# A change to a kernel

A Trainium2 kernel in Tile. Each change is traced through the code before it is run; then its result is given, and at the end why.

## The inputs

From the reference program:

~~~python
D_MODEL = 1024
BATCH = 1
SEQ = 256
DEPTH = 1
MEM_LEN = 256
CHUNK = 64
ML_HEADS = 4
ML_DV = D_MODEL // ML_HEADS
ML_DQK = ML_DV // 2
ML_QK_W = ML_HEADS * ML_DQK
ML_V_W = ML_HEADS * ML_DV
GDN_DK = 128
GDN_DV = 128
GDN_QK_HEADS = D_MODEL // GDN_DK
GDN_V_HEADS = 2 * GDN_QK_HEADS
GDN_QK_W = GDN_QK_HEADS * GDN_DK
GDN_V_W = GDN_V_HEADS * GDN_DV
GDN_CONV_CH = 2 * GDN_QK_W + GDN_V_W
CONV_K = 4
XA_HEADS = 4
XA_DH = D_MODEL // XA_HEADS
N_EXPERTS = 32
TOP_K = 4
D_EXPERT = D_MODEL
SWIGLU_LIMIT = 7.0
SWIGLU_ALPHA = 1.702
MOE_BLOCK = 256
DN_ALPHA = (2 * DEPTH) ** 0.25
DN_BETA = (8 * DEPTH) ** -0.25
LN_EPS = 1e-5
RMS_EPS = 1e-6
IN_SPLITS = (ML_QK_W, ML_QK_W, ML_V_W, ML_V_W, 2 * ML_HEADS,
             GDN_CONV_CH, GDN_V_W, GDN_V_HEADS, GDN_V_HEADS, D_MODEL, D_MODEL)
IN_W = sum(IN_SPLITS)
kernel_name = 'hybrid_mlstm_gdn_xattn_moe_deepnorm'
~~~

The reference program's inputs, by name, type and shape:

~~~text
x: float32 [1, 256, 1024]
mem: float32 [1, 256, 1024]
ln_in_g: float32 [1024]
ln_in_b: float32 [1024]
w_in: float32 [1, 1024, 11304]
ml_gate_bias: float32 [1, 8]
ml_norm_g: float32 [1, 1024]
gdn_conv_w: float32 [1, 4, 4096]
gdn_a_log: float32 [1, 16]
gdn_dt_bias: float32 [1, 16]
gdn_norm_g: float32 [1, 128]
w_branch_ml: float32 [1, 1024, 1024]
w_branch_gdn: float32 [1, 2048, 1024]
w_mix_out: float32 [1, 1024, 1024]
ln1_g: float32 [1, 1024]
ln1_b: float32 [1, 1024]
xa_wq: float32 [1, 1024, 1024]
xa_wk: float32 [1, 1024, 1024]
xa_wv: float32 [1, 1024, 1024]
xa_wo: float32 [1, 1024, 1024]
ln2_g: float32 [1, 1024]
ln2_b: float32 [1, 1024]
w_router: float32 [1, 1024, 32]
b_router: float32 [1, 32]
w_gu: float32 [1, 32, 1024, 2048]
b_gu: float32 [1, 32, 2048]
w_dn: float32 [1, 32, 1024, 1024]
b_dn: float32 [1, 32, 1024]
ln3_g: float32 [1, 1024]
ln3_b: float32 [1, 1024]
~~~

## The kernel

This version passes the check below. Parts that the changes do not touch are left out, as marked.

~~~python
from contextlib import ExitStack
import concourse.bass as bass
import concourse.tile as tile
from concourse import mybir
from concourse._compat import with_exitstack
F32 = mybir.dt.float32
F32R = mybir.dt.float32r
BF16 = mybir.dt.bfloat16
I32 = mybir.dt.int32
U32 = mybir.dt.uint32
AF = mybir.ActivationFunctionType
OP = mybir.AluOpType
AX = mybir.AxisListType
PSUM = bass.MemoryType.PSUM
DRAM = bass.MemoryType.DRAM
S = 256
D = 1024
KT = 8
CH = 64
NCH = S // CH
HQ = 8
# ... lines 22 to 53 left out
        self.first, self.last, self.evac, self.before, self.after = first, last, evac, before, after
        self.ps, self.half_evac = None, None
@with_exitstack
def tile_layer(ctx: ExitStack, tc: tile.TileContext, A, out, stop=None):
# ... lines 58 to 67 left out
    sm = ctx.enter_context(tc.tile_pool(name="small", bufs=2))
# ... lines 69 to 75 left out
    mk_pool = lctx.enter_context(tc.tile_pool(name="mix_small", bufs=1))
    def ps_proj(name):
        return psum.tile([128, 512], F32, name=name, tag="pp", bufs=3)
    def ps_misc(name):
        return psum.tile([128, 512], F32, name=name, tag="pt", bufs=5)
    def a1(shape, dt, name):
        return act1.tile(shape, dt, name=name, tag="a1")
    def a2(shape, dt, name):
        return act2.tile(shape, dt, name=name, tag="a2")
# ... lines 85 to 92 left out
    def load(b, by_cols=False):
        b.raw = wpool.tile([128, KT, 256], F32, name="w_raw", tag="w_raw", bufs=2)
        b.hi, b.lo = [], []
        for c in range(2 if by_cols else 0):
            cs = slice(c * 128, (c + 1) * 128)
# ... lines 98 to 103 left out
    def split_part(b, c):
# ... lines 105 to 110 left out
        nc.scalar.copy(hi, raw)
# ... lines 112 to 114 left out
    def half(b, c, ks=None):
        xh, xl = b.x
        if b.ps is None:
            if b.last and not b.half_evac:
                b.ps = ps_proj("ps_proj").rearrange("p (c t) -> p c t", c=2)
            else:
                b.ps = [ps_proj("ps_proj0")[:, :256], ps_misc("ps_proj1")[:, :256]]
        cs = slice(c * 128, (c + 1) * 128)
        o = b.ps[c] if isinstance(b.ps, list) else b.ps[:, c]
        for k in ks or range(KT):
            st, sp = b.first and k == 0, b.last and k == KT - 1
            if b.tm:
                wh, wl = b.hi[k // 4][:, k % 4], b.lo[k // 4][:, k % 4]
                nc.tensor.matmul(o, xh[:, k, cs], wh, start=st, stop=False, skip_group_check=True)
                nc.tensor.matmul(o, xh[:, k, cs], wl, start=False, stop=False, skip_group_check=True)
                nc.tensor.matmul(o, xl[:, k, cs], wh, start=False, stop=sp, skip_group_check=True)
            else:
                wh, wl = b.hi[c][:, k], b.lo[c][:, k]
                nc.tensor.matmul(o, wh, xh[:, k], start=st, stop=False, skip_group_check=True)
# ... lines 134 to 141 left out
    def drain(g):
        if g in sides:
            for _ in g:
# ... lines 145 to 184 left out
    def evac_now(gen):
        for _ in gen:
            pass
    ident = const.tile([128, 128], F32, name="ident")
    imj = mk_pool.tile([128, 128], F32, name="imj")
# ... lines 190 to 205 left out
    def affine_col(dst, src, g, b, on_act):
        if on_act:
            nc.scalar.activation(dst, src, AF.Identity, bias=b, scale=g)
        else:
            nc.vector.tensor_scalar(dst, src, g, b, op0=OP.mult, op1=OP.add)
    def transpose_split(src, hi, lo, gb=None):
        for kp in range(KT // 2):
            ps = ps_misc("ps_tr").rearrange("p (k t) -> p k t", k=2)
            for t in range(2):
                for k in range(2):
                    nc.tensor.transpose(ps[:, k, t * 128:(t + 1) * 128],
                                        src[:, t, (2 * kp + k) * 128:(2 * kp + k + 1) * 128], ident)
            h = ps
            if gb is not None:
                h = t2([128, 2, S], "hT")
                for k in range(2):
                    c = 2 * kp + k
                    affine_col(h[:, k], ps[:, k], gb[:, c:c + 1], gb[:, 8 + c:9 + c], bool(k))
            nc.scalar.copy(hi[:, 2 * kp:2 * kp + 2], h)
            nc.vector.tensor_sub(lo[:, 2 * kp:2 * kp + 2], h, hi[:, 2 * kp:2 * kp + 2])
            yield
    def gen_affine(gb, g, b, n):
        bcast_row(gb[:, 0], g)
        bcast_row(gb[:, 1], b)
        for _ in range(n):
            yield
        for t in range(2):
            yield
            nc.vector.tensor_mul(hres[:, t], hres[:, t], gb[:, 0])
            yield
            nc.vector.tensor_add(hres[:, t], hres[:, t], gb[:, 1])
    def small_params():
        P = {}
        P["gb_r"] = t2([16, 128], "gb_r")
        for i, nm in enumerate(("ln_in_g", "ln_in_b")):
            nc.gpsimd.dma_start(P["gb_r"][8 * i:8 * i + 8], A[nm].rearrange("(k p) -> k p", p=128))
        rb = P["rb"] = mk_pool.tile([128, 2], F32, name="rb")
        nc.gpsimd.memset(rb, 0.0)
        def col(dst, ap, off, n, step):
            nc.gpsimd.dma_start(dst, bass.AP(tensor=ap.tensor, offset=ap.offset + off, ap=[[step, n], [1, 1]]))
        col(rb[0:4, 0:1], A["ml_gate_bias"], 0, 4, 1)
        col(rb[64:68, 0:1], A["ml_gate_bias"], 4, 4, 1)
        for par in range(2):
            col(rb[96 + 8 * par:104 + 8 * par, 0:1], A["gdn_dt_bias"], par, 8, 2)
            col(rb[96 + 8 * par:104 + 8 * par, 1:2], A["gdn_a_log"], par, 8, 2)
        P["smif"] = mk_pool.tile([128, KT, 8], F32, name="smif")
        P["sgab"] = mk_pool.tile([128, KT, 32], F32, name="sgab")
        nc.gpsimd.dma_start(P["smif"], w_in[:, MIF0:MIF0 + 8].rearrange("(k p) c -> p k c", p=128))
        nc.gpsimd.dma_start(P["sgab"], w_in[:, GA0:GA0 + 32].rearrange("(k p) c -> p k c", p=128))
        P["cw_r"] = t2([128, 128], "cw_r")
        nc.gpsimd.dma_start(P["cw_r"], A["gdn_conv_w"][0].rearrange("j (t c) -> (j t) c", c=128))
        P["ng_r"] = t2([9, 128], "ng_r")
        nc.gpsimd.dma_start(P["ng_r"][0:8], A["ml_norm_g"][0].rearrange("(t c) -> t c", c=128))
        nc.gpsimd.dma_start(P["ng_r"][8:9], A["gdn_norm_g"])
        return P
    P = small_params()
    wsm = a2([128, KT, 128], F32, "wsm")
    wsm_s = a2([128, 2, KT, 128], F32R, "wsm_s")
    wsm_hi, wsm_lo = wsm_s[:, 0], wsm_s[:, 1]
    nc.gpsimd.memset(wsm, 0.0)
    mask128 = mk_pool.tile([128, 128], F32, name="mask128")
    nc.vector.tensor_scalar(mask128, imj, 0.0, NEG, op0=OP.is_lt, op1=OP.mult)
    mask_t = mk_pool.tile([128, CH], F32, name="mask_t")
    mask_n = mk_pool.tile([128, CH], F32, name="mask_n")
    for par in range(2):
        q = slice(par * 64, par * 64 + 64)
# ... lines 272 to 285 stand in the diff
    nc.gpsimd.tensor_copy(wsm[:, :, 0:4], P["smif"][:, :, 0:4])
    nc.gpsimd.tensor_copy(wsm[:, :, 64:68], P["smif"][:, :, 4:8])
    gab = P["sgab"].rearrange("p k (w h two) -> p k w two h", w=2, two=2)
    for par in range(2):
        nc.gpsimd.tensor_copy(wsm[:, :, 96 + 8 * par:104 + 8 * par], gab[:, :, 0, par])
        nc.gpsimd.tensor_copy(wsm[:, :, 32 + 8 * par:40 + 8 * par], gab[:, :, 1, par])
    hT_hi = a1([128, KT, S], F32R, "hT_hi")
    hT_lo = a1([128, KT, S], F32R, "hT_lo")
    memT_hi = a1([128, KT, S], F32R, "memT_hi")
    memT_lo = a1([128, KT, S], F32R, "memT_lo")
    kT_sp = a1([128, KT, S], F32, "kT_sp")
    kT_d = dram.tile([128, KT * S], F32, name="kT_d")
    memT_d = dram.tile([2, 128, KT * S], F32R, name="memT_d")
    C = {}
    def gen_ln_in():
        st = sm.tile([128, 2, 2, 6], F32, name="ln_st0")
        mv = sm.tile([128, 2, 4], F32, name="ln_mv0")
        for _ in range(LY0):
            yield
        for t in range(2):
            for i in range(2):
                nc.vector.bn_stats(st[:, t, i], hres[:, t, i * 512:(i + 1) * 512])
            nc.vector.bn_aggr(mv[:, t, 0:2], st[:, t])
        nc.scalar.activation(mv[:, :, 2], mv[:, :, 1], AF.Sqrt, bias=eps_ln)
        nc.vector.reciprocal(mv[:, :, 3], mv[:, :, 2])
        for _ in range(LY1):
            yield
        for t in range(2):
            nc.vector.tensor_scalar(hres[:, t], hres[:, t], mv[:, t, 0:1], mv[:, t, 3:4], op0=OP.subtract, op1=OP.mult)
        pg = ps_misc("ps_gbin")
        nc.tensor.transpose(pg[:, :16], P["gb_r"], ident[:16, :16])
        gbc = mk_pool.tile([128, 16], F32, name="gbc_in")
        nc.vector.tensor_copy(gbc, pg[:, :16])
        for _ in range(LY):
            yield
        for i, _ in enumerate(transpose_split(hres, hT_hi, hT_lo, gbc)):
            if i % LK == LK - 1:
                yield
    def ev_xk(u):
        def f(ps):
            nc.scalar.copy(kT_sp[:, 2 * u:2 * u + 2], ps)
            if u == 3:
                for i, m in enumerate((memT_hi, memT_lo)):
                    nc.gpsimd.dma_start(memT_d[i], m.rearrange("p k t -> p (k t)"))
                nc.gpsimd.dma_start(kT_d, kT_sp.rearrange("p k t -> p (k t)"))
            return
            yield
        return f
    def gen_rows0():
        fac = C["fac"] = mk_pool.tile([128, 1], F32, name="fac")
        nc.scalar.activation(fac, P["rb"][:, 1:2], AF.Exp)
        nc.vector.tensor_scalar(fac, fac, -1.0, None, op0=OP.mult)
        nc.scalar.copy(wsm_hi, wsm)
        nc.vector.tensor_sub(wsm_lo, wsm, wsm_hi)
# ... lines 340 to 347 stand in the diff
        nc.tensor.transpose(pv[:, 128:137], P["ng_r"], ident[:9, :9])
        cw = C["cw"] = mk_pool.tile([128, 4, 32], F32, name="cw")
        nc.vector.tensor_copy(cw, pv[:, 0:128].rearrange("p (j t) -> p j t", j=4))
        ng = C["ng"] = mk_pool.tile([128, 9], F32, name="ng")
        nc.vector.tensor_copy(ng, pv[:, 128:137])
        return
        yield
    def gen_rows():
        rb, fac = P["rb"], C["fac"]
        ps = ps_misc("ps_small")
        for k in range(KT):
            nc.tensor.matmul(ps[:, :S], wsm_hi[:, k], hT_hi[:, k], start=k == 0, stop=False)
            nc.tensor.matmul(ps[:, :S], wsm_hi[:, k], hT_lo[:, k], start=False, stop=False)
            nc.tensor.matmul(ps[:, :S], wsm_lo[:, k], hT_hi[:, k], start=False, stop=k == KT - 1)
        stack = C["stack"] = mk_pool.tile([96, S], F32, name="stack")
        nc.vector.memset(stack, 0.0)
        L = slice(64, 112)
        R = a2([128, 8, S], F32, "row_tmp")
        rows, sp_u, sp_w, sp_l, cum, dmul = (R[:, i] for i in range(6))
        li = R[0:MH, 6]
        bcum = R[0:MH, 7]
        nc.vector.tensor_scalar(rows[L], ps[L, :S], rb[L, 0:1], sgn[L], op0=OP.add, op1=OP.mult)
        nc.vector.tensor_scalar(li, ps[0:4, :S], rb[0:4, 0:1], None, op0=OP.add)
        nc.scalar.activation(sp_w[L], rows[L], AF.Abs)
        nc.scalar.activation(sp_u[L], sp_w[L], AF.Exp, scale=-1.0)
        nc.vector.memset(dmul, 1.0)
        for c in range(NCH):
            nc.vector.memset(dmul[96:128, c * CH:c * CH + 1], 0.0)
        nc.vector.tensor_scalar(sp_w[L], sp_u[L], 1.0, None, op0=OP.add)
        for _ in range(RY[0]):
            yield
        nc.scalar.activation(sp_l[L], sp_w[L], AF.Ln)
        nc.vector.scalar_tensor_tensor(sp_u[L], sp_w[L], 1.0, sp_u[L], op0=OP.subtract, op1=OP.subtract)
        nc.vector.reciprocal(sp_w[L], sp_w[L])
        for _ in range(RY[1]):
            yield
        nc.scalar.activation(stack[32:48], ps[32:48, :S], AF.Sigmoid)
        nc.vector.tensor_mul(sp_u[L], sp_u[L], sp_w[L])
        nc.vector.tensor_sub(sp_l[L], sp_l[L], sp_u[L])
        nc.vector.scalar_tensor_tensor(rows[L], rows[L], 0.0, sp_l[L], op0=OP.max, op1=OP.add)
        nc.vector.tensor_scalar(rows[L], rows[L], fac[L], None, op0=OP.mult)
        nc.vector.tensor_tensor_scan(cum[L], dmul[L], rows[L], 0.0, op0=OP.mult, op1=OP.add)
# ... lines 390 to 396 stand in the diff
        nc.scalar.copy(bcum, cum[64:68])
        for _ in range(RY[3]):
# ... lines 399 to 413 stand in the diff
        for _ in range(RY[4]):
            yield
        ma = rows[0:MH]
        nc.vector.tensor_sub(ma, li, bcum)
        nc.vector.memset(sp_u[0:MH], 0.0)
        mc = sp_l[0:MH]
        nc.vector.tensor_tensor_scan(mc, sp_u[0:MH], ma, 0.0, op0=OP.add, op1=OP.max)
        mcs = C["mcs"] = mk_pool.tile([32 + MH, S], F32R, name="mcs")
        nc.gpsimd.memset(mcs.bitcast(F32), 0.0)
        nc.scalar.copy(mcs[0:MH], mc)
        mfl = sp_w[0:MH]
        nc.vector.tensor_add(mfl, bcum, mc)
        for _ in range(RY[5]):
            yield
        nc.vector.tensor_sub(mcs[32:32 + MH], mc, mcs[0:MH])
        pe = ps_misc("ps_gtot")
        pe1 = pe[:, :NCH * HV].rearrange("p (c h) -> p c h", c=NCH)
        for c in range(NCH):
            nc.tensor.matmul(pe1[:, c], gam[:, c * CH + CH - 1:c * CH + CH].to_broadcast([16, 128]),
                             r16.rearrange("r p h -> r h p"), start=True, stop=True)
        pc = pe[:, 128:144].rearrange("p (t q h) -> p t q h", t=2, q=2)
        for t in range(2):
            nc.tensor.transpose(pc[:, t, 0], ma[:, t * 128:(t + 1) * 128], ident[:MH, :MH])
            nc.tensor.transpose(pc[:, t, 1], mfl[:, t * 128:(t + 1) * 128], ident[:MH, :MH])
        egt = C["egt"] = mk_pool.tile([128, NCH, HV], F32, name="egt")
        nc.scalar.activation(egt, pe1, AF.Exp)
        mflo = C["mflo"] = mk_pool.tile([128, 2, MH], F32, name="mflo")
        nc.scalar.activation(mflo, pc[:, :, 1], AF.Exp, scale=-1.0)
        mcol = C["mcol"] = mk_pool.tile([128, 2, MH], F32, name="mcol")
        nc.vector.tensor_copy(mcol, pc[:, :, 0])
    def gen_decay():
        gcol, gam = C["gcol"], C["gsp"]
        e_t = C["e_t"] = a2([128, HQ, NCH, CH], F32, "e_t")
        e_n = C["e_n"] = a2([128, HQ, NCH, CH], F32, "e_n")
        et2 = e_t.rearrange("p h c i -> p (h c) i")
        en2 = e_n.rearrange("p h c i -> p (h c) i")
        for hp in range(4):
            pd = ps_misc("ps_dec").rearrange("p (h c i) -> p h c i", h=2, c=NCH)
# ... lines 452 to 463 stand in the diff
            ms = slice(16 * hp, 16 * hp + 16)
            nc.scalar.activation(en2[:, ms], en2[:, ms], AF.Exp)
            nc.scalar.activation(et2[:, ms], et2[:, ms], AF.Exp)
    kq, vP, kdt = [], [], []
    ss = mk_pool.tile([128, NCH, 16], F32, name="ss")
    one_col = mk_pool.tile([128, 63], F32, name="one_col")
    nc.gpsimd.memset(one_col, 0.0)
    nc.gpsimd.memset(one_col[:, 31:32], 1.0)
    ss_sel = mk_pool.tile([64, 8, 2], F32, name="ss_sel")
    nc.gpsimd.memset(ss_sel, 0.0)
    for hh in range(2):
        p = slice(32 * hh, 32 * hh + 8)
        nc.gpsimd.tensor_copy(ss_sel[p, :, hh], ident[p, p])
    b2 = mk_pool.tile([128, NCH, HQ], F32, name="b2")
    begam = mk_pool.tile([128, NCH, HQ], F32, name="begam")
    rbeta = mk_pool.tile([128, NCH, HQ], F32, name="rbeta")
    def conv_taps(ps, ch0):
        cw = C["cw"]
        y = t2([128, 2, S], "cv_y")
        for c in range(2):
            nc.scalar.activation(y[:, c], ps[:, c], AF.Copy, scale=cw[:, 3, ch0 + c:ch0 + c + 1])
        for j in range(1, 4):
            for c in range(2):
                nc.vector.scalar_tensor_tensor(y[:, c, j:], ps[:, c, :S - j], cw[:, 3 - j, ch0 + c:ch0 + c + 1],
                                               y[:, c, j:], op0=OP.mult, op1=OP.add)
        return y
    def ev_k(u, is_q):
        def f(ps):
            if not kq:
                for i in range(2):
                    kq.append(a2([128, 4, NCH, 2, CH], F32, f"kq{i}"))
                    kdt.append(a2([128, 4, NCH, 128], F32, f"kdt{i}"))
            y = conv_taps(ps, 2 * u + (0 if is_q else 8))
            yield
            g, h0 = u // 2, 2 * (u % 2)
            own = kq[g][:, h0:h0 + 2, :, int(is_q)].rearrange("p h c i -> p (h c) i")
            nc.scalar.activation(own, y.rearrange("p h (c i) -> p (h c) i", i=CH), AF.Silu)
            if not is_q:
                dup = a1([128, 8, 2, CH], F32, "kdup")
                nc.gpsimd.tensor_copy(dup, own[:, :, None, :].to_broadcast([128, 8, 2, CH]))
            sq = t2([128, 2, S], "k_sq")
            nc.scalar.activation(sq.rearrange("p h (c i) -> p (h c) i", i=CH), own, AF.Square)
            yield
            yield
            if "ps_ss" not in C:
                C["ps_ss"] = ps_misc("ps_ss")[:64, :S]
            r = u + (0 if is_q else 4)
            for hh in range(2):
                nc.tensor.matmul(C["ps_ss"][32 * hh:32 * hh + 32], one_col[:, 31 - r:63 - r], sq[:, hh],
                                 start=r == 0, stop=r == 7)
            if is_q:
                return
            for hh in range(2):
                if u == 3 and hh:
                    p = ps_misc("ps_ssc")[:, :NCH * 16].rearrange("p (c h) -> p c h", c=NCH)
                    for c in range(NCH):
                        for par in range(2):
                            nc.tensor.matmul(p[par * 64:par * 64 + 64, c], ss_r[:, c * CH:(c + 1) * CH],
                                             ss_sel.rearrange("r a b -> r (a b)"), start=True, stop=True)
                    nc.vector.tensor_copy(ss, p)
                pk = ps_misc("ps_kt").rearrange("p (c d) -> p c d", c=NCH)
# ... lines 525 to 529 left out
                if KD[2 * u + hh]:
                    nc.vector.tensor_mul(kdt[g][:, h0 + hh], pk,
                                         C["edec"][:, :, 2 * u + hh:2 * u + hh + 1].to_broadcast([128, NCH, 128]))
                for c in range(0 if KD[2 * u + hh] else NCH):
                    nc.scalar.activation(kdt[g][:, h0 + hh, c], pk[:, c], AF.Copy,
                                         scale=C["edec"][:, c, 2 * u + hh:2 * u + hh + 1])
                yield
        return f
    def gen_kk():
        e_t, e_n, gcol = C["e_t"], C["e_n"], C["gcol"]
        yield
        t = sm.tile([128, NCH, HQ], F32, name="b2_t")
        nc.vector.tensor_scalar(t, ss[:, :, HQ:], 1e-6, None, op0=OP.add)
        nc.vector.reciprocal(b2, t)
        nc.vector.tensor_mul(b2, b2, gcol[:, :, 1])
        nc.scalar.activation(t, t, AF.Sqrt)
        nc.vector.reciprocal(t, t)
        nc.vector.tensor_mul(rbeta, t, gcol[:, :, 1])
        nc.vector.tensor_mul(begam, b2, C["egam"])
        for hh in range(HQ):
            pk = ps_misc("ps_kk").rearrange("p (c w i) -> p c w i", c=NCH, w=2)
            kv = kq[hh // 4][:, hh % 4]
            for c in range(NCH):
                for par in range(2):
                    nc.tensor.matmul(pk[par * 64:par * 64 + 64, c], kv[:, c, 0], kv[:, c].rearrange("p w i -> p (w i)"),
                                     start=True, stop=True)
            nc.vector.tensor_mul(e_n[:, hh], e_n[:, hh], b2[:, :, hh][:, :, None].to_broadcast([128, NCH, CH]))
            nc.vector.tensor_mul(e_n[:, hh], e_n[:, hh], pk[:, :, 0])
            nc.vector.tensor_mul(e_t[:, hh], e_t[:, hh], pk[:, :, 1])
            yield
    def gen_inv():
        a_n = C["e_n"]
# ... lines 562 to 573 left out
        for _ in range(4):
            yield
        for j in range(31):
            n = 31 - j
            nc.vector.tensor_tensor(t1[:, :n, :j + 1], am[:, j + 1:, j:j + 1].to_broadcast([128, n, j + 1]),
                                    xm[:, j:j + 1, :j + 1].to_broadcast([128, n, j + 1]), op=OP.mult)
            nc.vector.tensor_sub(xm[:, j + 1:, :j + 1], xm[:, j + 1:, :j + 1], t1[:, :n, :j + 1])
            if j % JY == JY - 1:
                yield
        nc.vector.tensor_copy(xmt, xm.rearrange("p i j -> p j i"))
        x_t = C["x_t"] = a2([128, HQ * NCH, CH], F32, "x_t")
        for par in range(2):
            nc.gpsimd.memset(x_t[par * 64 + 32:par * 64 + 64, :, 0:32], 0.0)
        xt_d = dram.tile([4, 32, 32, 32], F32, name="xt_d")
        x_d = dram.tile([2, 32, 32, 32], F32, name="x_d")
        nc.gpsimd.dma_start(xt_d.rearrange("q m j i -> (q m) j i"), xmt)
        for par in range(2):
            nc.gpsimd.dma_start(x_d[par], xm[par * 64:par * 64 + 32])
        x_n = [t2([128, 16, 32], "x_n") for _ in range(2)]
        for q in (1, 3, 0, 2):
            b = q % 2
            nc.gpsimd.dma_start(x_t[q * 32:(q + 1) * 32, :, b * 32:b * 32 + 32], xt_d[q].rearrange("m j i -> j m i"))
        for par in range(2):
            for hf in range(2):
                nc.gpsimd.dma_start(x_n[hf][par * 64:par * 64 + 32],
                                    x_d[par, hf * 16:hf * 16 + 16].rearrange("m i j -> i m j"))
        for _ in range(IY):
            yield
        for hf in range(2):
            ms = slice(hf * 16, hf * 16 + 16)
            w_s = t2([128, 16, 32], "w_s")
            pw = ps_misc("ps_w").rearrange("p (m i) -> p m i", i=32)
            for m in range(16):
                mm = hf * 16 + m
                for p0 in (0, 64):
                    nc.tensor.matmul(pw[p0:p0 + 32, m], an2[p0 + 32:p0 + 64, mm, 0:32], x_t[p0 + 32:p0 + 64, mm, 32:64],
                                     start=True, stop=True)
            for p0 in (0, 64):
                nc.vector.tensor_copy(w_s[p0:p0 + 32], pw[p0:p0 + 32])
            yield
            py = ps_misc("ps_y").rearrange("p (m i) -> p m i", i=32)
            for m in range(16):
                for p0 in (0, 64):
                    nc.tensor.matmul(py[p0:p0 + 32, m], x_n[hf][p0:p0 + 32, m], w_s[p0:p0 + 32, m], start=True, stop=True)
            for p0 in (0, 64):
                nc.vector.tensor_scalar(x_t[p0:p0 + 32, ms, 32:64], py[p0:p0 + 32], -1.0, None, op0=OP.mult)
            yield
    def ev_v(u):
        def f(ps):
            if not vP:
                for i in range(2):
                    vP.append(a2([128, 4, NCH, 128], F32, f"vP{i}"))
            y = conv_taps(ps, 16 + 2 * u)
            yield
            vt = t2([128, NCH, 2, CH], "v_t")
            nc.scalar.activation(vt.rearrange("p c a i -> p a c i"), y.rearrange("p a (c i) -> p a c i", i=CH), AF.Silu)
            yield
            yield
            pv = ps_misc("ps_vt").rearrange("p (c d) -> p c d", c=NCH)
            for c in range(NCH):
                nc.tensor.transpose(pv[:, c], vt[:, c].rearrange("p a i -> p (a i)"), ident)
            for c in range(NCH):
                nc.scalar.activation(vP[u // 4][:, u % 4, c], pv[:, c], AF.Copy, scale=rbeta[:, c, u:u + 1])
# ... lines 637 to 642 stand in the diff
        egam, egt = C["egam"], C["egt"]
        st = a2([128, HQ, 2, 128], F32, "state")
        for c in range(NCH):
            V = {}
            def key_state(g):
                gs = slice(4 * g, 4 * g + 4)
                p = ps_misc("ps_ks").rearrange("p (h d) -> p h d", h=4)
                for k in range(4):
                    for par in range(2):
                        nc.tensor.matmul(p[par * 64:par * 64 + 64, k], kq[g][:, k, c, 0], st[:, 4 * g + k, par],
                                         start=True, stop=True)
                t1 = t2([128, 4, 128], "sc_t")
                nc.vector.tensor_mul(t1, p, begam[:, c, gs][:, :, None].to_broadcast([128, 4, 128]))
# ... lines 656 to 668 stand in the diff
                        for par in range(2):
                            nc.tensor.matmul(p[par * 64:par * 64 + 64, k], kq[g][:, k, c, 1], st[:, 4 * g + k, par],
                                             start=True, stop=True)
                    nc.vector.tensor_mul(vP[g][:, :, c], p, egam[:, c, gs][:, :, None].to_broadcast([128, 4, 128]))
            def update(g):
                gs = slice(4 * g, 4 * g + 4)
                if c + 1 < NCH:
                    if c:
                        nc.vector.tensor_mul(st[:, gs], st[:, gs],
                                             egt[:, c, 8 * g:8 * g + 8].rearrange("p (h a) -> p h a", a=2)[:, :, :, None]
                                             .to_broadcast([128, 4, 2, 128]))
# ... lines 680 to 704 stand in the diff
            if c:
                key_state(0)
                yield
                key_state(1)
            solve(0)
            yield
            solve(1)
            update(0)
            yield
            update(1)
            output(0)
            yield
            output(1)
        t = sm.tile([128, NCH, HQ], F32, name="os_t")
        nc.vector.tensor_scalar(t, ss[:, :, :HQ], 128e-6, 128e-12, op0=OP.mult, op1=OP.add)
        nc.vector.scalar_tensor_tensor(t, oss, 1.0 / 128.0, t, op0=OP.mult, op1=OP.add)
        nc.scalar.activation(t, t, AF.Sqrt)
        nc.vector.reciprocal(t, t)
        oT = C["oT"] = [a2([128, KT, S], F32, f"oT{g}") for g in range(2)]
        for g in range(2):
            for c in range(NCH):
                o = vP[g][:, :, c]
                nc.vector.tensor_mul(o, o, t[:, c, 4 * g:4 * g + 4][:, :, None].to_broadcast([128, 4, 128]))
                yield
                p = ps_misc("ps_ot").rearrange("p (h a t) -> p h a t", h=4, a=2)
                for k in range(4):
                    nc.tensor.transpose(p[:, k].rearrange("p a t -> p (a t)"), o[:, k], ident)
                nc.scalar.activation(oT[g].rearrange("p (h a) t -> p h a t", a=2)[:, :, :, c * CH:(c + 1) * CH], p,
                                     AF.Copy, scale=C["ng"][:, 8:9])
    M = {}
    def ev_mqk(u):
        def f(ps):
            if "qk" not in M:
                M["qk"] = a1([128, 2, MH, S], F32, "mqk")
            nc.scalar.activation(M["qk"][:, u // 2, 2 * (u % 2):2 * (u % 2) + 2], ps, AF.Copy,
                                 scale=1.0 if u < 2 else 128.0 ** -0.5)
            return
            yield
        return f
    def ev_mv(u):
        def f(ps):
            if "v" not in M:
                M["v"] = a1([128, 2, MH, 256], F32, "mvt")
            nc.scalar.copy(M["v"][:, :, u], ps)
            return
            yield
        return f
    def gen_mlstm():
        mqk, mvt, mc, mcol, mflo = M["qk"], M["v"], C["mcs"], C["mcol"], C["mflo"]
        hm = M["h"] = a1([128, 2, D], F32, "hm")
        v4 = mk_pool.tile([128, 3, MH, 2], F32, name="ml_v")
        E = {}
        def scores(hd):
            pa = ps_misc("ps_crow")
            nc.tensor.matmul(pa[:, :S], sel_m[:, hd], mc, start=True, stop=True)
            pb = ps_misc("ps_ms")
# ... lines 761 to 763 left out
            nc.vector.tensor_scalar(e[:, 0:256], pa[:, 0:256], -1.0, mcol[:, 0, hd:hd + 1], op0=OP.mult, op1=OP.add)
            nc.vector.tensor_scalar(e[:, 256:384], pa[:, 128:256], -1.0, mcol[:, 1, hd:hd + 1], op0=OP.mult, op1=OP.add)
            ed = e.rearrange("p (a b) -> p a b", a=3)[:, 0::2]
            nc.vector.tensor_add(ed, ed, mask128[:, None, :].to_broadcast([128, 2, 128]))
# ... lines 768 to 770 left out
        def values(hd):
            e = E[hd]
            pn = ps_misc("ps_mn").rearrange("p (t d) -> p t d", t=2)
            pd = ps_misc("ps_md")
            for t in range(2):
# ... lines 776 to 778 left out
                for jt, p in enumerate(pj):
                    nc.tensor.matmul(pd[:, t:t + 1], p, ones[:, 0:1], start=jt == 0, stop=jt == t)
            d = v4[:, 0, hd]
            nc.scalar.activation(d, pd[:, 0:2], AF.Abs)
# ... lines 783 to 811 left out
    def ev_mo(u):
        def f(ps):
# ... lines 814 to 821 left out
            p = ps_misc("ps_hmT").rearrange("p (k t) -> p k t", k=2)
# ... lines 823 to 829 left out
            ks = slice(2 * u, 2 * u + 2)
            nc.scalar.copy(hi[:, ks], sg)
# ... lines 832 to 841 left out
    def ev_gz(u):
        def f(ps):
            drain(C["scan"])
            if len(og) <= u // 4:
                og.append((a2([128, KT, S], F32R, f"og_hi{u // 4}"), a2([128, KT, S], F32R, f"og_lo{u // 4}")))
# ... lines 847 to 849 left out
            ks = slice(2 * (u % 4), 2 * (u % 4) + 2)
            nc.vector.tensor_mul(sg, sg, C["oT"][u // 4][:, ks])
            yield
            nc.scalar.copy(hi[:, ks], sg)
# ... lines 854 to 864 left out
    def ev_yg(u):
        def f(ps):
# ... lines 867 to 869 left out
            ks = slice(2 * u, 2 * u + 2)
# ... lines 871 to 873 left out
            nc.scalar.copy(mT[0][:, ks], sg)
# ... lines 875 to 878 left out
    LN = {}
    def ev_res(which, u):
        def f(ps, t=slice(0, 2)):
            if which not in LN:
                LN[which] = (sm.tile([128, 2, 4, 6], F32, name=f"ln_st{which}"), sm.tile([128, 2, 4], F32, name=f"ln_mv{which}"))
            cs = slice(u * 256, (u + 1) * 256)
            nc.vector.scalar_tensor_tensor(hres[:, t, cs], hres[:, t, cs], ALPHA, ps, op0=OP.mult, op1=OP.add)
            for i in (range(2) if isinstance(t, slice) else [t]):
# ... lines 887 to 890 left out
    def ev_norm(which):
        def f(ps, t):
            for _ in ev_res(which, 3)(ps, t):
                pass
            st, mv = LN[which]
            nc.vector.bn_aggr(mv[:, t, 0:2], st[:, t])
            nc.scalar.activation(mv[:, t, 2:3], mv[:, t, 1:2], AF.Sqrt, bias=eps_ln)
            nc.vector.reciprocal(mv[:, t, 3:4], mv[:, t, 2:3])
            nc.vector.tensor_scalar(hres[:, t], hres[:, t], mv[:, t, 0:1], mv[:, t, 3:4], op0=OP.subtract, op1=OP.mult)
# ... lines 900 to 927 left out
    def spin(n):
        for _ in range(n):
            nc.tensor.matmul(idle[:, :128], ident, ident, start=True, stop=True)
    spin(SPIN[0])
    trs = [ps_misc("ps_tr").rearrange("p (k t) -> p k t", k=2) for _ in range(4)]
# ... lines 933 to 936 left out
    for i, ps in enumerate(trs):
        ks = slice(2 * i, 2 * i + 2)
        nc.scalar.copy(memT_hi[:, ks], ps)
# ... lines 940 to 947 left out
    def start_kk():
        def g():
            yield from gen_kk()
            yield from gen_inv()
            while C.get("v_done", 0) < HQ:
# ... lines 953 to 1011 left out
    def load_expert_tile():
# ... lines 1013 to 1030 left out
        else:
            k = i - 8
            for q in range(2) if n == NE * 12 - 1 else [slice(0, 2)]:
# ... lines 1034 to 1057 left out
    def gen_ln1():
        pg2 = ps_misc("ps_g2")
# ... lines 1060 to 1063 left out
        for _ in range(LN1Y):
# ... lines 1065 to 1070 left out
    def gen_router():
        pb = ps_misc("ps_rb")
# ... lines 1073 to 1079 left out
        nc.vector.tensor_reduce(id4, ident.rearrange("p (g e) -> p e g", g=4), axis=AX.X, op=OP.add)
        RT["w"] = wr
        nc.vector.tensor_mul(wr, wr, gbc[:, 16:24][:, :, None].to_broadcast([128, KT, NE]))
        yield
        dg = RT["dg"] = [t2([128, 4, 128], "diag") for _ in range(2)]
# ... lines 1085 to 1088 left out
    def ev_xv(u):
        def f(ps):
            if "v" not in XA:
                XA["v"] = a1([128, 2, D], F32, "xv")
            nc.scalar.copy(XA["v"][:, :, u * 256:(u + 1) * 256], ps)
# ... lines 1094 to 1096 left out
    def attention(hd, q):
# ... lines 1098 to 1100 left out
        pss = ps_misc("ps_xs").rearrange("p (t m) -> p t m", t=2)
# ... lines 1102 to 1114 left out
        ppt = ps_misc("ps_xpt").rearrange("p (m t) -> p m t", m=2)
# ... lines 1116 to 1119 left out
        nc.scalar.copy(pT, ppt)
        yield
        po = ps_misc("ps_xo").rearrange("p (d t) -> p d t", d=2)
# ... lines 1123 to 1126 left out
        ks = slice(2 * hd, 2 * hd + 2)
        nc.scalar.copy(XA["o"][0][:, ks], po)
# ... lines 1129 to 1150 left out
        b.before = fetch(R1)
# ... lines 1152 to 1162 left out
    for b in wo_b[:2]:
        b.ps = [(ps_proj if b is wo_b[0] else ps_misc)("ps_proj%d" % c)[:, :256] for c in range(2)]
# ... lines 1165 to 1179 left out
    wo_b[2].ps = [(ps_misc if c else ps_proj)("ps_proj%d" % c)[:, :256] for c in range(2)]
# ... lines 1181 to 1200 left out
    moe = ctx.enter_context(tc.tile_pool(name="moe", bufs=1, reuse_waits="tile"))
# ... lines 1202 to 1205 left out
    def to_zT(t, ps2):
        for kq in range(2):
# ... lines 1208 to 1211 left out
            (nc.vector.tensor_copy if t and kq else nc.scalar.copy)(zT[:, 4 * kq:4 * kq + 4, t * 128:(t + 1) * 128], ps)
    def logits(t, ps):
        for k in range(KT):
            q = slice(k % 4 * NE, k % 4 * NE + NE)
            nc.tensor.matmul(ps[q, 0:128], RT["w"][:, k], zT[:, k, t * 128:(t + 1) * 128], start=k < 4, stop=k >= 4,
                             tile_position=(0, k % 4 * NE))
        row = t2([128, 128], "lg_r")
# ... lines 1219 to 1224 left out
    to_zT(0, [ps_misc("ps_zT") for _ in range(2)])
# ... lines 1226 to 1229 left out
    def ps_x(name):
        return psum.tile([128, 512], F32, name=name, tag="px", bufs=2)
# ... lines 1232 to 1241 left out
    def gu_bias(e, i):
        w = ps_gu("ps_u" if i else "ps_g")
        for n in range(2):
            g = 2 * i + n
            nc.tensor.matmul(w[n * 64:n * 64 + 64],
                             ident[g * 32:(g + 1) * 32, g * 32 + e:g * 32 + e + 1].to_broadcast([NE, CAP]),
# ... lines 1248 to 1260 left out
    def selection(b, t):
        if b not in XG:
            XG[b] = (moe.tile([128, 2, EB, CAP], F32, name="oh"), moe.tile([128, KT, EB, CAP], F32, name="xg"), {})
        nc.vector.tensor_tensor(XG[b][0][:, t], io64[:, None, :].to_broadcast([128, EB, CAP]),
                                pos[:, t, b * EB:(b + 1) * EB][:, :, None].to_broadcast([128, EB, CAP]), op=OP.is_equal)
# ... lines 1266 to 1282 left out
    def choose(t, lg):
        nc.vector.max(top[:, t], lg)
        nc.vector.max_index(tix[:, t], top[:, t], lg)
        nc.vector.tensor_tensor(oh4[:, t], io32[:, None, :].to_broadcast([128, 4, NE]),
                                tix[:, t, 0:4][:, :, None].to_broadcast([128, 4, NE]), op=OP.is_equal)
        with nc.allow_low_precision("counts of 0 and 1"):
            nc.vector.tensor_reduce(rtb[:, t], oh4[:, t].rearrange("p k e -> p e k"), axis=AX.X, op=OP.add)
    def slots(t):
        nc.tensor.matmul(pp[:, t], tri, rtb[:, t], start=not t, stop=True, skip_group_check=True)
        nc.vector.scalar_tensor_tensor(pos[:, t], pp[:, t], 1.0, rtb[:, t], op0=OP.add, op1=OP.mult)
# ... lines 1293 to 1296 left out
    to_zT(1, [ps_gu("ps_zT") for _ in range(2)])
# ... lines 1298 to 1317 left out
    def gather_rest():
# ... lines 1319 to 1323 left out
        nc.scalar.copy(cnt, pp[:, 2])
# ... lines 1325 to 1335 left out
    def gates():
        nc.vector.tensor_tensor(w4, top[:, :, 0:4], top[:, :, 0:1].to_broadcast([128, 2, 4]), op=OP.subtract)
        nc.scalar.activation(w4, w4, AF.Exp)
        nc.vector.tensor_reduce(wsum[:, :, 0], w4, axis=AX.X, op=OP.add)
        nc.vector.reciprocal(wsum[:, :, 1], wsum[:, :, 0])
        nc.vector.tensor_mul(w4, w4, wsum[:, :, 1:2].to_broadcast([128, 2, 4]))
        for t in range(2):
            nc.vector.tensor_mul(oh4[:, t], oh4[:, t], w4[:, t][:, :, None].to_broadcast([128, 4, NE]))
        nc.vector.tensor_reduce(gate, oh4.rearrange("p t k e -> p t e k"), axis=AX.X, op=OP.add)
        nc.vector.tensor_scalar(ov, cnt, float(CAP), None, op0=OP.is_gt)
        nc.vector.memset(zr32, 0.0)
        nc.vector.tensor_tensor_scan(rank, zr32, ov, 0.0, op0=OP.add, op1=OP.add)
        nc.vector.tensor_copy(nov, rank[0:1, NE - 1:NE])
        nc.vector.scalar_tensor_tensor(gov, pos, float(CAP), gate, op0=OP.is_gt, op1=OP.mult)
    def gates_transposed():
# ... lines 1351 to 1354 left out
        nc.vector.tensor_copy(g2[:, :, :, 0:NE], gate[:, :, None, :].to_broadcast([128, 2, 2, NE]))
# ... lines 1356 to 1359 left out
    def swiglu(pg, pu):
        g = t2([128, 512], "sw_g")
        nc.vector.tensor_scalar(g, pg, 7.0, None, op0=OP.min)
# ... lines 1363 to 1366 left out
        nc.vector.scalar_tensor_tensor(g, u, 1.0, g, op0=OP.add, op1=OP.mult)
        nc.vector.tensor_mul(g, g, sg)
        return g
    def combine(e, ct, y, ts=range(2)):
        for t in ts:
            for n in range(2):
                q = slice(n * 64, n * 64 + 64)
# ... lines 1374 to 1379 left out
    def last_norm(gb3, yo):
# ... lines 1381 to 1385 left out
        def scaled(t, n):
            ns = slice(n * 512, (n + 1) * 512)
            nc.vector.scalar_tensor_tensor(yo[:, t, ns], pacc[t][n], mv3[:, t, 0:1], gb3[:, 0, ns],
                                           op0=OP.subtract, op1=OP.mult)
        def shifted(t, n):
            ns = slice(n * 512, (n + 1) * 512)
            nc.vector.scalar_tensor_tensor(yo[:, t, ns], yo[:, t, ns], sd3[:, t:t + 1], gb3[:, 1, ns],
                                           op0=OP.mult, op1=OP.add)
        def store(t, n):
            ns = slice(n * 512, (n + 1) * 512)
# ... lines 1396 to 1415 left out
    def overflow(n_ov, cur, ovt, brow, ovw):
        hT, aT = ovt[:, 0], ovt[:, 1]
        sel = moe.tile([128, NE], F32, name="ov_sel")
        gc = moe.tile([128, 4], F32, name="ov_gc")
        scr = moe.tile([128, NE], F32, name="ov_scr")
        eid = moe.tile([1, 1], I32, name="ov_eid")
        with tc.For_i(0, n_ov, 1):
            nc.vector.scalar_tensor_tensor(sel, rank, cur, ov, op0=OP.is_equal, op1=OP.mult)
            nc.vector.tensor_scalar(cur, cur, 1.0, None, op0=OP.add)
            for t in range(2):
                nc.vector.scalar_tensor_tensor(scr, gov[:, t], 1.0, sel, op0=OP.mult, op1=OP.mult,
                                               accum_out=gc[:, t:t + 1])
            nc.vector.scalar_tensor_tensor(scr, io32, 1.0, sel, op0=OP.mult, op1=OP.mult, accum_out=gc[:, 2:3])
            nc.vector.tensor_copy(eid, gc[0:1, 2:3])
# ... lines 1430 to 1432 left out
            for t in range(2):
# ... lines 1434 to 1439 left out
                for j in range(2):
# ... lines 1441 to 1456 left out
                    nc.scalar.copy(aT[:, 4 * j:4 * j + 4].rearrange("p b s -> p (b s)"), pa)
# ... lines 1458 to 1464 left out
                for n in range(2):
                    ysb = t2([128, 512], "ov_ys")
                    nc.scalar.activation(ysb, py[n], AF.Copy, scale=gc[:, t:t + 1])
                    nc.vector.tensor_add(pacc[t][n], pacc[t][n], ysb)
            last_norm(gb3, yo)
    def front(e):
# ... lines 1471 to 1474 left out
        def gated():
            for t in range(2):
                nc.vector.tensor_scalar(og[:, t], oh[:, t, ei:ei + 1].to_broadcast([128, 2, CAP]),
# ... lines 1478 to 1480 left out
        pg, pu = [gu_bias(e, i) for i in range(2)] if e else gu0
        for k in range(KT):
            for w, c0 in ((pg, 0), (pu, D)):
# ... lines 1484 to 1499 left out
        a = swiglu(pg, pu)
        if e == 0:
            for t in range(2):
                for n in range(2):
                    q = slice(n * 64, n * 64 + 33)
# ... lines 1505 to 1507 left out
    def turn(a):
# ... lines 1509 to 1513 left out
        nc.scalar.copy(aT.rearrange("p b n s -> p (b n s)"), pa)
# ... lines 1515 to 1522 left out
    def down(e, aT):
        wt = W["t"]
        py = ps_x("ps_y")
# ... lines 1526 to 1531 left out
        nc.scalar.copy(y, py)
        return y
    aT = ct = None
    for e in range(NE):
        while W["n"] < min(NE * 12, 12 * e + 8 + RING - (e == 0)):
            load_expert_tile()
        if e == NE - 1:
# ... lines 1539 to 1548 left out
            ovw = [a1([128, 2 * D], F32, "ov_w") for _ in range(2)]
# ... lines 1550 to 1583 left out
~~~

## The check

Each version is built for the chip and then run in the instruction-level simulator with its race detector on. The run must end, and the outputs must be finite and agree with the reference within bounds. A version can fail by a data race, a semaphore race, a deadlock, NaN or inf, wrong values, a read of memory that it has not written, or a refusal by the build. The simulator fills memory that was never written with NaN and refuses most reads of bytes that still belong to an earlier tile. Tile gives a tile its slot at its first write; tiles of one tag take their slots in the order in which the code first writes them, while other ready work may be reordered; a deadlock over slots is found when the kernel is built.

## Change 1, to the kernel above

~~~diff
--- before.py
+++ after.py
@@ -272,14 +272,21 @@
         nc.vector.tensor_scalar(mask_t[q], imj[q, par * 64:par * 64 + 64], 0.0, NEG, op0=OP.is_lt, op1=OP.mult)
         nc.vector.tensor_scalar(mask_n[q], imj[q, par * 64:par * 64 + 64], 0.0, NEG, op0=OP.is_ge, op1=OP.mult)
     sel_m = mk_pool.tile([32 + MH, MH, 128], F32R, name="sel_m")
-    sel_t = a2([48, HQ * 128 + S], F32R, "sel_p")
-    sel_p = sel_t[:, :HQ * 128].rearrange("r (h a j) -> r h a j", h=HQ, a=2)
+    sel_t = a2([48, 3 * HQ // 2 * 128 + S], F32R, "sel_p")
+    sel_p = sel_t[:, :3 * HQ // 2 * 128].rearrange("r (h a j) -> r h a j", h=3 * HQ // 2, a=2)
     r16 = mk_pool.tile([16, 2, HQ], F32, name="r16")
     nc.vector.tensor_copy(r16, ident[:16, :16].rearrange("r (p h) -> r p h", p=2))
-    rst = mk_pool.tile([96, 2, 3, HQ], F32, name="rst")
+    r16x = mk_pool.tile([16, 2, HQ], F32, name="r16x")
+    for par in range(2):
+        for od in range(2):
+            nc.vector.tensor_copy(r16x.rearrange("r p (h o) -> r p h o", o=2)[:, par, :, od],
+                                  r16.rearrange("r p (h o) -> r p h o", o=2)[:, par ^ od, :, od])
+    rst = mk_pool.tile([96, 2, 5, HQ], F32, name="rst")
     nc.vector.memset(rst, 0.0)
     for q in range(3):
         nc.vector.tensor_copy(rst[32 * q:32 * q + 16, :, q, :], r16)
+    for q in (0, 2):
+        nc.vector.tensor_copy(rst[32 * q:32 * q + 16, :, 3 + q // 2, :], r16x)
     sgn = mk_pool.tile([128, 1], F32, name="sgn")
     nc.vector.memset(sgn[:96], -1.0)
     nc.vector.memset(sgn[96:], 1.0)
@@ -340,8 +347,10 @@
         nc.gpsimd.memset(sel_t.bitcast(F32), 0.0)
         nc.gpsimd.memset(sel_m.bitcast(F32), 0.0)
         for q in (0, 32):
-            nc.gpsimd.tensor_copy(sel_p[q:q + 16],
-                                  r16.rearrange("r p h -> r h p")[:, :, :, None].to_broadcast([16, HQ, 2, 64]))
+            nc.gpsimd.tensor_copy(sel_p[q:q + 16, :HQ],
+                                  r16x.rearrange("r p h -> r h p")[:, :, :, None].to_broadcast([16, HQ, 2, 64]))
+            nc.gpsimd.tensor_copy(sel_p[q:q + 16, HQ:],
+                                  r16.rearrange("r p (h o) -> r o h p", o=2)[:, 1, :, :, None].to_broadcast([16, HQ // 2, 2, 64]))
             nc.gpsimd.tensor_copy(sel_m[q:q + MH], ident[:MH, :MH][:, :, None].to_broadcast([MH, MH, 128]))
         pv = ps_misc("ps_vec")
         nc.tensor.transpose(pv[:, 0:128], P["cw_r"], ident)
@@ -390,7 +399,7 @@
         for _ in range(RY[2]):
             yield
         nc.scalar.copy(stack[0:16], cum[96:112])
-        gsp = C["gsp"] = sel_t[:, HQ * 128:]
+        gsp = C["gsp"] = sel_t[:, 3 * HQ // 2 * 128:]
         nc.scalar.copy(gsp[0:16], stack[0:16])
         nc.vector.tensor_copy(stack[64:80].rearrange("r (c i) -> r c i", i=CH),
                               cum[96:112].rearrange("r (c i) -> r c i", i=CH)[:, :, CH - 1:CH].to_broadcast([16, NCH, CH]))
@@ -399,15 +408,15 @@
             yield
         gam = stack[0:16]
         nc.vector.tensor_sub(gsp[32:48], gam, gsp[0:16])
-        pg = ps_misc("ps_gcol")[:, :NCH * 24].rearrange("p (c q h) -> p c q h", c=NCH, q=3)
+        pg = ps_misc("ps_gcol")[:, :NCH * 40].rearrange("p (c q h) -> p c q h", c=NCH, q=5)
         for c in range(NCH):
             for par in range(2):
                 nc.tensor.matmul(pg[par * 64:par * 64 + 64, c], stack[:, c * CH:(c + 1) * CH],
                                  rst[:, par], start=True, stop=True)
-        gcol = C["gcol"] = mk_pool.tile([128, NCH, 3, HQ], F32, name="gcol")
+        gcol = C["gcol"] = mk_pool.tile([128, NCH, 5, HQ], F32, name="gcol")
         nc.vector.tensor_copy(gcol, pg)
         edec = C["edec"] = mk_pool.tile([128, NCH, HQ], F32, name="edec")
-        nc.vector.tensor_sub(edec, gcol[:, :, 2], gcol[:, :, 0])
+        nc.vector.tensor_sub(edec, gcol[:, :, 4], gcol[:, :, 3])
         nc.scalar.activation(edec, edec, AF.Exp)
         egam = C["egam"] = mk_pool.tile([128, NCH, HQ], F32, name="egam")
         nc.scalar.activation(egam, gcol[:, :, 0], AF.Exp)
@@ -452,12 +461,18 @@
             for k in range(2):
                 nc.tensor.matmul(pd[:, k], sel_p[:, 2 * hp + k].rearrange("r a j -> r (a j)"), gam,
                                  start=True, stop=True)
+            px = ps_misc("ps_dex")[:, :S].rearrange("p (c i) -> p c i", c=NCH)
+            nc.tensor.matmul(px, sel_p[:, HQ + hp].rearrange("r a j -> r (a j)"), gam, start=True, stop=True)
             hs = slice(2 * hp, 2 * hp + 2)
-            gc = gcol[:, :, 0, hs].rearrange("p c h -> p h c")
+            gc = gcol[:, :, 3, hs].rearrange("p c h -> p h c")
             nc.vector.tensor_tensor(e_t[:, hs], pd, gc[:, :, :, None].to_broadcast([128, 2, NCH, CH]), op=OP.subtract)
             ms = slice(8 * hp, 8 * hp + 8)
-            nc.vector.scalar_tensor_tensor(en2[:, ms], et2[:, ms], -1.0, mask_n[:, None, :].to_broadcast([128, 8, CH]),
+            nc.vector.tensor_tensor(e_n[:, 2 * hp + 1], gcol[:, :, 0, 2 * hp + 1][:, :, None].to_broadcast([128, NCH, CH]), px,
+                                    op=OP.subtract)
+            nc.vector.scalar_tensor_tensor(e_n[:, 2 * hp], e_t[:, 2 * hp], -1.0, mask_n[:, None, :].to_broadcast([128, NCH, CH]),
                                            op0=OP.mult, op1=OP.add)
+            nc.vector.tensor_tensor(e_n[:, 2 * hp + 1], e_n[:, 2 * hp + 1], mask_n[:, None, :].to_broadcast([128, NCH, CH]),
+                                    op=OP.add)
             nc.vector.tensor_tensor(et2[:, ms], et2[:, ms], mask_t[:, None, :].to_broadcast([128, 8, CH]), op=OP.add)
             yield
         for hp in range(2):
@@ -637,6 +652,8 @@
             C["v_done"] = C.get("v_done", 0) + 1
         return f
     oss = mk_pool.tile([128, NCH, HQ], F32, name="oss")
+    def place(k, par):
+        return slice((par ^ (k % 2)) * 64, (par ^ (k % 2)) * 64 + 64)
     def gen_scan():
         x_t = C["x_t"].rearrange("p (h c) i -> p h c i", h=HQ)
         attn = C["e_t"]
@@ -656,13 +673,14 @@
                 nc.vector.tensor_sub(vP[g][:, :, c], vP[g][:, :, c], t1)
             def solve(g):
                 gs = slice(4 * g, 4 * g + 4)
-                p = ps_misc("ps_vn").rearrange("p (h d) -> p h d", h=4)
+                p = [ps_misc("ps_vn")[:, :256].rearrange("p (h d) -> p h d", h=2) for _ in range(2)]
                 for k in range(4):
                     for par in range(2):
                         q = slice(par * 64, par * 64 + 64)
-                        nc.tensor.matmul(p[q, k], x_t[q, 4 * g + k, c], vP[g][q, k, c], start=True, stop=True)
+                        nc.tensor.matmul(p[k % 2][place(k, par), k // 2], x_t[q, 4 * g + k, c], vP[g][q, k, c], start=True, stop=True)
                 V[g] = t2([128, 4, 128], "vn")
-                nc.scalar.copy(V[g], p)
+                for i in range(2):
+                    nc.scalar.copy(V[g].rearrange("p (h o) d -> p o h d", o=2)[:, i], p[i])
                 if c:
                     p = ps_misc("ps_qs").rearrange("p (h d) -> p h d", h=4)
                     for k in range(4):
@@ -680,25 +698,31 @@
                     pd = [ps_misc("ps_ds").rearrange("p (h d) -> p h d", h=4) for _ in range(2)]
                     for k in range(4):
                         for par in range(2):
-                            q = slice(par * 64, par * 64 + 64)
-                            nc.tensor.matmul(pd[par][:, k], kdt[g][q, k, c], V[g][q, k], start=True, stop=True)
-                    for par in range(2):
+                            q = place(k, par)
+                            nc.tensor.matmul(pd[par ^ (k % 2)][:, k], kdt[g][q, k, c], V[g][q, k], start=True, stop=True)
+                    sx = st[:, gs].rearrange("p (h o) a d -> p h (o a) d", o=2)
+                    for i in range(2):
+                        sv = sx[:, :, 1:3] if i else sx[:, :, 0:4:3]
+                        pv = pd[i].rearrange("p (h o) d -> p h o d", o=2)
                         if c:
-                            nc.vector.tensor_add(st[:, gs, par], st[:, gs, par], pd[par])
+                            nc.vector.tensor_add(sv, sv, pv)
                         else:
-                            nc.vector.tensor_copy(st[:, gs, par], pd[par])
+                            nc.vector.tensor_copy(sv, pv)
             def output(g):
                 gs = slice(4 * g, 4 * g + 4)
                 o = vP[g][:, :, c]
-                p = ps_misc("ps_o").rearrange("p (h d) -> p h d", h=4)
+                p = [ps_misc("ps_o")[:, :256].rearrange("p (h d) -> p h d", h=2) for _ in range(2)]
                 for k in range(4):
                     for par in range(2):
-                        q = slice(par * 64, par * 64 + 64)
-                        nc.tensor.matmul(p[q, k], attn[q, 4 * g + k, c], V[g][q, k], start=True, stop=True)
-                if c:
-                    nc.vector.tensor_add(o, o, p)
-                else:
-                    nc.vector.tensor_copy(o, p)
+                        q = place(k, par)
+                        nc.tensor.matmul(p[k % 2][par * 64:par * 64 + 64, k // 2], attn[q, 4 * g + k, c], V[g][q, k],
+                                         start=True, stop=True)
+                o2 = vP[g].rearrange("p (h o) c d -> p o h c d", o=2)[:, :, :, c]
+                for i in range(2):
+                    if c:
+                        nc.vector.tensor_add(o2[:, i], o2[:, i], p[i])
+                    else:
+                        nc.vector.tensor_copy(o2[:, i], p[i])
                 osq = t2([128, 4, 128], "o_sq")
                 nc.scalar.activation(osq, o, AF.Square)
                 nc.vector.tensor_reduce(oss[:, c, gs], osq, axis=AX.X, op=OP.add)
~~~

### Trace

1. Hunks in order.
- H1: `sel_t` widens to `3*HQ//2*128 + S` = 1536+256 = 1792 f32r columns (tag a2). New `r16x`. `rst` gets 5 slots.
- H2: `sel_p[:, :8]` is filled from `r16x`, `sel_p[:, 8:12]` from `r16`.
- H3: `gsp` offset moves to 1536.
- H4: `pg` has 160 columns, `gcol` 5 slots, `edec` uses slots 4 and 3.
- H5: new PSUM tile `px` (tag pt), `e_t` from slot 3, `e_n` split into even and odd heads.
- H6: `place(k, par)`.
- H7: `solve` uses two "ps_vn" tiles.
- H8: `update` changes `q`, the `pd` index and the state views. `output` uses two "ps_o" tiles.

2. `r16x`. `r16[r,p,h]` = 1 where r = 8p+h. The copy gives `r16x[r,par,h] = r16[r, par^(h%2), h]`. The four (par, od) copies cover all 16 columns. In the new layout, partition half `a` of head slot h holds parity `a^(h%2)`. Even heads stay natural and odd heads are swapped, matching `place`.

3. `rst`, `gcol`. After the `memset`, q=0 writes slot 3 on rows 0:16 (gamma) and q=2 writes slot `3+1` = 4 on rows 64:80 (chunk-end gamma). Starts 0 and 64 are legal. `rst[:, par]` is 40 contiguous columns, and `pg` holds 4×40 = 160 ≤ 512 in one bank. Slots 0–2 stay natural, so `egam`, `b2`, `rbeta` and `begam` do too. `edec` = exp(slot 4 − slot 3) is swapped for odd heads.

4. Does `kdt` tolerate a swapped `edec`? `kdt[g][:, h0+hh] = pk * edec[..., 2u+hh]`. `dup` broadcasts `own` over a 2-wide axis, so the keys carry no parity. The transposes into `pk` are left out (lines 525–529). From the printed lines, parity enters only through `edec`, so `kdt` half `par^(h%2)` holds parity par, with h%2 = k%2 because h = 4g+k.

5. Space. `sel_t` is 1792×4 = 7168 B per partition. The same tag holds `wsm_s` at 2×8×128×4 = 8192 B, so the slot size does not change. The `mk_pool` growth is 64+128+256 B, and the SBUF total cannot be formed from the printed lines.

6. `sel_p` fill. The `memset` covers all of `sel_t`. Slots 8+hp take `r16[r, p, 2hp+1]` through `"r p (h o) -> r o h p"[:, 1]`, shape [16,4,2], broadcast to 64 columns. This is the natural selector for the odd head of pair hp. Both copies are on GpSimd, SBUF only, with three free dims. `gsp` spans 1536:1792, disjoint from `sel_p`.

7. `gen_decay`, hp=0. `pd[:,0]` and `pd[:,1]` hold gamma rows in the swapped layout. `gc` is slot 3, also swapped, so `e_t[p,h,c,i]` = γ_i − γ_p is consistent per half. Head 0 is natural, so `e_n[:,0] = -e_t[:,0] + mask_n` equals the old formula. It reads `e_t` before the `mask_t` add, as written. For head 1, `e_n` = `gcol[:,:,0,1]` − `px` = γ_p − γ_i natural, plus `mask_n`. That instruction has one PSUM input. hp=3 uses slot 11 and heads 6 and 7, all in range. `mask_t` is built the same way for both halves relative to the local index, so the swap leaves it valid. `px` is its own tile, hence its own bank, and it is read inside the same trip.

8. `gen_kk`. Both halves of `pk` come from the same `kv`, so `e_t *= pk[:,:,1]` is indifferent to the swap. `e_n` uses natural `b2`. `x_t` derives from `e_n` and stays natural.

9. `solve`, data. k=0: rows q of `x_t`/`vP` go to `p[0][par half, 0]`. k=1: par 0 goes to `p[1][64:128,0]` and par 1 to `p[1][0:64,0]`. k=2 and k=3 use column block 1. Both tiles are fully written over 256 columns. The copy view `[:, i]` sends `p[i][:, j]` to `V[:, 2j+i]`, so `V` is swapped for odd k.

10. `solve`, banks. The Trainium skill, page "PSUM — Partial Sum Buffer", states that different row tiles of one tiling mode writing one bank × quadrant collide. Row tile is the operand start (par×64). In `p[0]`, row tile 0 writes only quadrants 0–1 and row tile 64 only quadrants 2–3. In `p[1]`, row 0 writes quadrants 2–3 and row 64 writes 0–1, for both k=1 and k=3. Each quadrant has one row tile. Had all four k shared one tile, k=0 and k=1 would have met; `p[k % 2]` separates them. Every matmul has `start=True, stop=True`, so cleared bits lose no partial sum. The Trainium skill, page "TensorE: Matmul & The Clock Gate", derives the row position from the operands and the column position from the output, so (0,64) and (64,0) are expressible. `gen_inv` has the (32,0) form.

11. `update`. `q = place(k, par)` selects parity par in both `kdt` and `V`. The output tile index `par^(k%2)` equals the row half, so `pd[0]` takes only row tile 0 and `pd[1]` only row tile 64. `pd[i][:,k]` holds parity `i^(k%2)`. `sx` index is 2o+a. For i=0 the targets are (o0,a0)=0 and (o1,a1)=3, which is `0:4:3`. For i=1 they are (o0,a1)=1 and (o1,a0)=2, which is `1:3`. The grouping `(o a)` has strides 256 and 128, so it merges. At c=0 the copies fill all four, so `st` is fully written before `key_state` at c=1. At c=3 the block is skipped by `c + 1 < NCH`.

12. `output`. `attn[q]` and `V[q]` are both swapped, parity par, and the result lands in the natural half par. `p[0]` has row par to half par, and `p[1]` has row par^1 to half par, again one row tile per quadrant. `o2[:, i]` is `vP[g][:, 2j+i, c]`, matching `p[i][:, j]`. For c>0 it adds onto the natural `q·S·egam` term written in `solve`. `osq` reads `o` after both writes, which Tile tracks.

13. Slot deadlock on tag pt (`bufs=5`)? Each new pair is written and evacuated with no `yield` between. The peak per function is 2 tiles, 3 with "ps_qs", and each release depends only on instructions written before the next allocation. Long holders include "ps_ss", "ps_proj1", and `ps_small` in `gen_rows`. If `gen_decay` overlaps `ev_k`, it needs 2 slots beside those, which leaves room within 5. `update` already took 2 at once. The interleaving schedule (lines 145–184, 953–1011) is left out.

14. Weighing. Swapped operands (`edec`, `kdt`, `e_t`, `V`) meet only each other, and natural ones (`x_t`, `vP`, `st`, `egam`) stay natural. No fault follows from the printed lines. The riskiest new access is the cross-half matmul into `p[k % 2][place(k, par), k // 2]`, closed by the `k % 2` split that keeps one row tile per bank quadrant. Residual risk lies in pt slot pressure and the unprinted lines. The forecast is a pass.

Verdict before the run: it passes the check (chance of passing: 80 in 100).

### Result

The version passed the check. It also gave the right result on a Trainium2 chip.

## Why change 1 passed

A near version failed with a data race:

~~~text
PsumBankConflict: PSUM bank conflict (core 0): PE WRITE(ps_ds_3194) and the earlier PE WRITE(ps_ds_3194) both use PSUM bank 3, partitions 0-31, and nothing orders them: the earlier instruction is PE instruction #1991 and engine PE is only synchronized with PE instructions through #1958. PSUM collision: two Tensor Engine matmuls from different row tiles (stationary operands at SBUF partitions 0 and 64, tiling mode 64x128) write the same PSUM bank quadrant (partitions 0-127 and 0-127) without ordering. The PE array runs different row tiles of one tiling mode concurrently; on trn2 this is NRT error 1004 (PSUM_COLLISION) at 4 or more fp32 columns per matmul and silently wrong sums at 1-2 columns [cut]
~~~

From that version to this one:

~~~diff
--- before.py
+++ after.py
@@ -700,10 +700,13 @@
                         for par in range(2):
                             q = place(k, par)
-                            nc.tensor.matmul(pd[par][:, k], kdt[g][q, k, c], V[g][q, k], start=True, stop=True)
-                    for par in range(2):
+                            nc.tensor.matmul(pd[par ^ (k % 2)][:, k], kdt[g][q, k, c], V[g][q, k], start=True, stop=True)
+                    sx = st[:, gs].rearrange("p (h o) a d -> p h (o a) d", o=2)
+                    for i in range(2):
+                        sv = sx[:, :, 1:3] if i else sx[:, :, 0:4:3]
+                        pv = pd[i].rearrange("p (h o) d -> p h o d", o=2)
                         if c:
-                            nc.vector.tensor_add(st[:, gs, par], st[:, gs, par], pd[par])
+                            nc.vector.tensor_add(sv, sv, pv)
                         else:
-                            nc.vector.tensor_copy(st[:, gs, par], pd[par])
+                            nc.vector.tensor_copy(sv, pv)
             def output(g):
                 gs = slice(4 * g, 4 * g + 4)
~~~

The weakest place is the matmul into "ps_ds" in `update`. With `q = place(k, par)`, the operands `kdt[g][q, k, c]` and `V[g][q, k]` start at partition `(par ^ (k % 2)) * 64`, and each output covers all 128 partitions of its tile.

The near version wrote `pd[par][:, k]`. There `pd[0]` took k=0 from row tile 0 and k=1 from row tile 64, and `pd[1]` the reverse. The message reports this pattern: two PE writes to `ps_ds_3194` in bank 3, stationary operands at partitions 0 and 64, nothing ordering them. Which k values form the pair is not named; two adjacent k of one tile is likely.

The rule stands in the message and in the Trainium skill, page "PSUM — Partial Sum Buffer": two TensorE writes from different row tiles of one tiling mode into one bank × quadrant, with nothing ordering them, collide. The two agree.

`pd[par ^ (k % 2)][:, k]` makes the tile index equal the row half, so each bank sees one row tile. The line `pd[par][:, k]` also stood in the original passing kernel, where `q = slice(par * 64, par * 64 + 64)` tied the row half to `par`. Tile i now holds parity `i ^ (k % 2)`, and the views `sx[:, :, 0:4:3]` and `sx[:, :, 1:3]` return each block to its natural place in `st`.

The trace in hindsight. The forecast was right. Step 11 decided it: the index `par ^ (k % 2)` equals the row half, so each "ps_ds" tile takes one row tile. Steps 10 and 12 closed the same hazard for "ps_vn" and "ps_o".

Step 14 named the `solve` matmul as riskiest; the near version failed in `update`. No run of a single-tile `solve` with the `place` outputs is shown.

Step 4 rested on the left-out transposes into `pk`, step 13 on the left-out interleaving, and step 5 on an SBUF total that could not be formed. The pass settles the slot and space doubts, and the correct chip result settles the `kdt` layout.

To carry over. When a change moves a matmul's operands to another partition half, list for each PSUM tile the operand start partitions of every matmul of one tiling mode that writes each quadrant, and confirm there is only one, or that something orders the writes. If the tile index is changed to achieve that, check that the evacuation views follow the new index.
